# A change to a kernel

A Trainium2 kernel in raw Bass. Each change is traced through the code before it is run; then its result is given, and at the end why.

## The inputs

From the reference program:

~~~python
D_MODEL = 1024
BATCH = 1
SEQ = 1024
DEPTH = 1
DEC_BATCH = 1
DEC_SEQ = 256
PAST_LEN = 128
N_META = 16
HEAD_DIM = 64
N_HEADS = 8
N_KV_HEADS = 2
Q_PER_KV = N_HEADS // N_KV_HEADS
ATTN_W = N_HEADS * HEAD_DIM
KV_W = N_KV_HEADS * HEAD_DIM
REC_W = D_MODEL // 2
REC_BLOCKS = 8
REC_BW = REC_W // REC_BLOCKS
MIX_W = ATTN_W + REC_W
IN_COLS = ATTN_W + 2 * KV_W + 2 * REC_W
CONV_W = 4
CONV_LEFT = 2
RG_C = 8.0
WINDOW = 128
ATTN_BLK = 128
ROT_DIM = HEAD_DIM // 4
ROPE_THETA = 500000.0
N_GROUPS = 4
EXP_PER_GROUP = 8
N_EXPERTS = N_GROUPS * EXP_PER_GROUP
TOP_K = 2
D_EXPERT = D_MODEL // 2
MOE_BLK = 256
EPS = 1e-6
kernel_name = 'hymba_rglru_swa_hier_moe_encoder'
~~~

The reference program's inputs, by name, type and shape:

~~~text
x_prompt: float32 [1, 1024, 1024]
x_sample: float32 [1, 256, 1024]
meta_tokens: float32 [16, 1024]
ln_mix_g: float32 [1, 1024]
w_in: float32 [1, 1024, 1792]
conv_w: float32 [1, 4, 512]
conv_b: float32 [1, 512]
w_rgate_fwd: float32 [1, 8, 64, 64]
b_rgate_fwd: float32 [1, 512]
w_igate_fwd: float32 [1, 8, 64, 64]
b_igate_fwd: float32 [1, 512]
lam_fwd: float32 [1, 512]
w_rgate_bwd: float32 [1, 8, 64, 64]
b_rgate_bwd: float32 [1, 512]
w_igate_bwd: float32 [1, 8, 64, 64]
b_igate_bwd: float32 [1, 512]
lam_bwd: float32 [1, 512]
attn_sink: float32 [1, 8]
g_attn_out: float32 [1, 512]
g_rec_out: float32 [1, 512]
w_out: float32 [1, 1024, 1024]
ln_ffn_g: float32 [1, 1024]
w_router_grp: float32 [1, 1024, 4]
b_router_grp: float32 [1, 4]
w_router_exp: float32 [1, 1024, 32]
b_router_exp: float32 [1, 32]
w_exp_gate: float32 [1, 32, 1024, 512]
w_exp_up: float32 [1, 32, 1024, 512]
w_exp_down: float32 [1, 32, 512, 1024]
ln_final_g: float32 [1024]
~~~

## The kernel

This version passes the check below. Parts that the changes do not touch are left out, as marked.

~~~python
from contextlib import ExitStack, contextmanager
import numpy as np
import concourse.bass as bass
from concourse import mybir
F32 = mybir.dt.float32
F32R = mybir.dt.float32r
I32 = mybir.dt.int32
U32 = mybir.dt.uint32
ALU = mybir.AluOpType
ACT = mybir.ActivationFunctionType
AX = mybir.AxisListType
P = 128
D = 1024
META = 16
SEQS = (1024, 256)
REAL = sum(SEQS)
NB = REAL // P
COLS = META + REAL
KD = D // P
HEADS = 8
HD = 64
ATTN = HEADS * HD
REC = 512
FT = REC // P
FTILES = 14
NCH = 3
CH = COLS // NCH
BANK = 512
EXP = 32
FE = 512
EPS = 1e-6
NEG = -1e30
RING = 2
WIN = 3 * P
KEYS = WIN + META
# ... lines 36 to 46 left out
ROWS = REAL + P
ROUT = 40
def done(t):
# ... lines 50 to 56 left out
        def sem(name):
            made.append(ctx.enter_context(nc.semaphore(name)))
            return made[-1]
# ... lines 60 to 65 left out
def encoder(nc, a, out):
    top = ExitStack()
    with top:
        def sem(name):
            return top.enter_context(nc.semaphore(name))
        def dram(name, shape, dt):
            return nc.dram_tensor(name, shape, dt, kind="Internal").ap()
        h2_dram = dram("h2_dram", [ROWS, D], F32)
# ... lines 74 to 78 left out
        def keep(name, shape, dt=F32):
            return top.enter_context(nc.sbuf_tensor(name, shape, dt))
# ... lines 81 to 84 left out
        with ExitStack() as mixer:
            at = {}
            def mk(name, shape, dt=F32):
                at[name] = -(-nc.sbuf_base // 32) * 32
                return mixer.enter_context(nc.sbuf_tensor(name, shape, dt))
# ... lines 90 to 102 left out
            ps = mixer.enter_context(nc.psum_tensor("ps", [P, 8, BANK], F32))
# ... lines 104 to 106 left out
            last = mix(nc, mixer, sem, block, at, ps, a, (k_pre, v_pre), q_pre, rec, rstd_rec, wo_hi, wo_lo, k_dram, v_tok, v_meta,
                       ident, eps_t, iota_e, counts, h2_dram, u_dram, list_dram)
            make_table, store_table = plan(nc, mixer, sem, block, planned, counts, table_dram)
            experts(nc, mixer, sem, block, at, ps, a, last, ident, eps_t, table, table_in, make_table, store_table, list_dram, u_dram, h2_dram, late_dram, out)
def project(nc, sem, a, feat, k_pre, v_pre, ident, eps_t, iota_e, list_dram, h2_dram, u_dram, late_dram):
    with ExitStack() as ctx:
        def sb(name, shape, dt=F32):
            return ctx.enter_context(nc.sbuf_tensor(name, shape, dt))
        XT = FT
        xr = sb("xr", [P, FT, XRW])
        h_hi = sb("h_hi", [P, KD, COLS], F32R)
        h_lo = sb("h_lo", [P, KD, COLS], F32R)
# ... lines 119 to 136 left out
        ssq = [sb(f"ssq{s}", [P, 1]) for s in range(RING)]
        rms = [sb(f"rms{s}", [P, 1]) for s in range(RING)]
        rstd = [sb(f"rstd{s}", [P, 1]) for s in range(RING)]
        ps = ctx.enter_context(nc.psum_tensor("pj", [P, 8, BANK], F32))
# ... lines 141 to 156 left out
        x_turned = sem("x_turned")
# ... lines 158 to 182 left out
        def rows(t):
# ... lines 184 to 193 left out
        def _(sp):
            sp.dma_start(ident[:, :], a["ident"]).then_inc(consts_in, 16)
            sp.dma_start(g_bc, a["ln_mix_g"][0].partition_broadcast(P)).then_inc(consts_in, 16)
            def load_x(t, s):
                sp.wait_ge(xn_done, free(t))
                src = a["meta"] if isinstance(t, int) and t == 0 else a["x"][bass.ds(t * P - P, P), :]
                sp.dma_start(x_in[s][0:rows(t), :], src).then_inc(x_arrived[s], 16)
# ... lines 201 to 207 left out
            sp.dma_start(h2_dram[REAL:ROWS, :], zeros).then_inc(fill_dma, 16)
# ... lines 209 to 228 left out
        def _(pool):
# ... lines 230 to 233 left out
            pool.iota(spare, pattern=[[0, 2 * LINE]], base=REAL, channel_multiplier=1).then_inc(fills, 1)
        @block.scalar
        def _(act):
# ... lines 237 to 242 left out
            def norm(t, s, round_):
                n = rows(t)
                act.wait_ge(x_arrived[s], 16 * (round_ + 1))
                act.wait_ge(x_turned, free(t))
                act.activation(xn[s][0:n, :], x_in[s][0:n, :], ACT.Square, accum_out=ssq[s][0:n, :]).then_inc(squared, 1)
                act.wait_ge(squared, t + 1)
                act.activation(rms[s][0:n, :], ssq[s][0:n, :], ACT.Sqrt, bias=eps_t[0:n, :], scale=1.0 / D).then_inc(rms_done, 1)
            def hi(t, s):
                n = rows(t)
                act.wait_ge(x_turned, done(t))
                act.activation(h_hi[:, :, bass.ds(col(t), n)],
                               tr[s].rearrange("p b (k c) -> p (b k) c", c=P)[:, :, 0:n], ACT.Copy).then_inc(h_hi_done, 1)
            def split_w(f, s, round_):
# ... lines 256 to 260 left out
                act.activation(w_hi[s][:, :, :], w_raw[s][:, :, :], ACT.Copy).then_inc(w_hi_done, 1)
            def evacuate(f, s, c, put):
                act.wait_ge(proj_done, NCH * f + c + 1 + 2 * NCH)
                put(ps[:, (NCH * s + c) % 2, :], c).then_inc(proj_out, 1)
# ... lines 265 to 296 left out
            for c in range(NCH):
                for f in range(2):
                    n = 2 * c + f
                    act.wait_ge(proj_done, n + 1 + 2 * NCH)
                    put_xr(f)(ps[:, FIRST_BANKS[c][f], :], c).then_inc(proj_out, 1)
# ... lines 302 to 345 left out
        def _(dve):
# ... lines 347 to 355 left out
            def norm(t, s):
                n = rows(t)
                dve.wait_ge(rms_done, t + 1)
                dve.reciprocal(rstd[s][0:n, :], rms[s][0:n, :]).then_inc(rstd_done, 1)
                dve.wait_ge(rstd_done, t + 1)
                dve.scalar_tensor_tensor(out=xn[s][0:n, :], in0=x_in[s][0:n, :], scalar=rstd[s][0:n, :],
                                         in1=g_bc[0:n, :], op0=ALU.mult, op1=ALU.mult).then_inc(xn_done, 1)
            def lo(t, s):
                n = rows(t)
                dve.wait_ge(h_hi_done, done(t))
                dst = bass.ds(col(t), n)
                dve.tensor_tensor(h_lo[:, :, dst], tr[s].rearrange("p b (k c) -> p (b k) c", c=P)[:, :, 0:n],
                                  h_hi[:, :, dst].bitcast(F32), ALU.subtract).then_inc(h_lo_done, 1)
            def split_w(f, s):
                dve.wait_ge(w_hi_done, done(f))
                dve.tensor_tensor(w_lo[s][:, :, :], w_raw[s][:, :, :], w_hi[s][:, :, :].bitcast(F32),
                                  ALU.subtract).then_inc(w_lo_done, 1)
# ... lines 373 to 422 left out
            dve.wait_ge(conv_done, FT + 1)
# ... lines 424 to 454 left out
        def _(pe):
            pe.sem_inc(x_turned, RING)
# ... lines 457 to 459 left out
            def turn(t, s):
                n = rows(t)
                pe.wait_ge(xn_done, done(t))
                pe.wait_ge(h_lo_done, free(t))
                for k in range(KD):
                    mm = pe.transpose(tr[s][:, k // 4, (k % 4) * P:(k % 4) * P + n], xn[s][0:n, k * P:(k + 1) * P],
                                      ident[0:n, 0:n])
                mm.then_inc(x_turned, 1)
            def third(s, c, bank, ks=range(KD)):
                cols = slice(c * CH, (c + 1) * CH)
                for k in ks:
                    for n, (w, h) in enumerate(((w_hi, h_hi), (w_hi, h_lo), (w_lo, h_hi))):
                        mm = pe.matmul(ps[:, bank, 0:CH], w[s][:, k, :], h[:, k, cols],
                                       start=(k == 0 and n == 0), stop=(k == KD - 1 and n == 2))
                if ks[-1] == KD - 1:
                    mm.then_inc(proj_done, 1)
            def tile(f, s):
                pe.wait_ge(w_lo_done, done(f))
# ... lines 478 to 480 left out
            def gate_products(k, d):
                pe.wait_ge(gates_in, 16 * k + 16)
                pe.wait_ge(conv_done, k + 2)
                for bank, g, read in ((ps_r, 2 * d, r_done), (ps_i, 2 * d + 1, i_done)):
                    pe.wait_ge(read, 2 * k + d + 1)
                    for c in range(3):
                        n = min(BANK, RW - c * BANK)
                        mm = pe.matmul(bank[:, c, 0:n], gates[:, g, :], one(xr, k, c * BANK, c * BANK + n),
                                       start=True, stop=True)
                    mm.then_inc(gates_done, 1)
# ... lines 491 to 493 left out
            for c in range(NCH):
                for f in range(2):
                    for ks in (range(0, KD // 2), range(KD // 2, KD)):
# ... lines 497 to 499 left out
                        pe.wait_ge(h_lo_done, done(LAST_ROWS[c]))
                        pe.wait_ge(w_lo_done, done(f))
# ... lines 502 to 511 left out
def keys(nc, sem, a, k_pre, v_pre, yg, k_dram, v_tok, v_meta, wo_hi, wo_lo, rstd_rec, ident, eps_t):
    with ExitStack() as ctx:
        def sb(name, shape, dt=F32):
            return ctx.enter_context(nc.sbuf_tensor(name, shape, dt))
# ... lines 516 to 520 left out
        k_hi = sb("k_hi", [P, META + P + REAL + P], F32R)
        k_lo = sb("k_lo", [P, META + P + REAL + P], F32R)
        k_sin = sin
        v_small = sb("v_small", [META, P])
        square = sb("square", [P, FT, REAL])
        g_out = sb("g_out", [P, KD])
        wo_raw = sb("wo_raw", [P, KD, D])
        rms_r = sb("rms_r", [P, NB])
        ssq_r = sb("ssq_r", [P, NB])
        ps_k = ctx.enter_context(nc.psum_tensor("ps_k", [P, 3, BANK], F32))
        ps_v = ctx.enter_context(nc.psum_tensor("ps_v", [P, 3, BANK], F32))
        ps_s = ctx.enter_context(nc.psum_tensor("ps_s", [P, BANK], F32))
        ps_m = ctx.enter_context(nc.psum_tensor("ps_m", [P, BANK], F32))
# ... lines 534 to 554 left out
        columns = ((slice(0, META), slice(0, META)), (slice(META + P, META + P + REAL), slice(META, COLS)))
        block = ctx.enter_context(nc.Block())
        @block.sync
        def _(sp):
# ... lines 559 to 571 left out
            for part, (k, done) in enumerate(((k_hi, k_hi_done), (k_lo, k_lo_done))):
                sp.wait_ge(done, 1)
                for g in range(2):
                    for rows in (slice(0, HD), slice(HD, P)):
                        sp.dma_start(k_dram[rows, g, part, :].bitcast(F32), k[g * HD:(g + 1) * HD, :].bitcast(F32)).then_inc(k_stored, 16)
# ... lines 577 to 579 left out
        def _(pool):
            pool.memset(v_meta[:, :], 0.0).then_inc(cleared, 1)
            pool.memset(ones[:, :], 1.0).then_inc(cleared, 1)
            for t in (k_hi, k_lo):
                for lo in (META, META + P + REAL):
# ... lines 585 to 590 left out
        def _(pe):
            pe.transpose(ps_m[0:META, 0:P], v_pre[:, 0:META], ident[:, :]).then_inc(v_turned, 1)
            for b in range(NB):
                mm = pe.transpose(ps_v[:, b // 4, (b % 4) * P:(b % 4 + 1) * P],
                                  v_pre[:, META + b * P:META + (b + 1) * P], ident[:, :])
            mm.then_inc(v_turned, 1)
            pe.wait_ge(swap_in, 16)
            for c in range(NCH):
                mm = pe.matmul(ps_k[:, c, 0:CH], swap[:, :], k_pre[:, c * CH:(c + 1) * CH], start=True, stop=True)
            mm.then_inc(k_swapped, 1)
            pe.wait_ge(cleared, 4)
            for ft in range(FT):
                pe.wait_ge(sq_done, ft + 1)
                for b in range(NB):
                    n = ft * NB + b
                    mm = pe.matmul(ps_s[:, n:n + 1], square[:, ft, b * P:(b + 1) * P], ones[:, :], start=True, stop=True)
            mm.then_inc(ss_done, 1)
        @block.scalar
        def _(act):
            act.wait_ge(v_turned, 1)
            act.activation(v_small[:, :], ps_m[0:META, 0:P], ACT.Copy).then_inc(v_out, 1)
            act.wait_ge(v_turned, 2)
            act.activation(v_tok[:, P:(NB + 1) * P], ps_v[:, :, :].rearrange("p b c -> p (b c)")[:, 0:REAL], ACT.Copy)
            for ft in range(FT):
                act.activation(square[:, ft, :], yg[:, ft, META:COLS], ACT.Square).then_inc(sq_done, 1)
            act.wait_ge(k_summed, 1)
            for dst, src in columns:
                ins = act.activation(k_hi[:, dst], k_cos[:, src], ACT.Copy)
            ins.then_inc(k_hi_done, 1)
            act.wait_ge(g_out_in, 16)
            for k in range(KD):
                act.wait_ge(wo_in[k], 16)
                act.activation(wo_hi[:, k, :], wo_raw[:, k, :], ACT.Copy, scale=g_out[:, k:k + 1]).then_inc(wo_hi_done, 1)
# ... lines 624 to 626 left out
        def _(dve):
# ... lines 628 to 636 left out
            for dst, src in columns:
                ins = dve.tensor_tensor(k_lo[:, dst], k_cos[:, src], k_hi[:, dst].bitcast(F32), ALU.subtract)
            ins.then_inc(k_lo_done, 1)
            for k in range(KD):
                if k == KD // 2:
                    dve.wait_ge(ss_done, 1)
                    dve.tensor_reduce(ssq_r[:, :], ps_s[:, 0:FT * NB].rearrange("p (f b) -> p b f", b=NB), AX.X,
                                      ALU.add).then_inc(ss_summed, 1)
                dve.wait_ge(wo_hi_done, k + 1)
                dve.scalar_tensor_tensor(out=wo_lo[:, k, :], in0=wo_raw[:, k, :], scalar=g_out[:, k:k + 1],
                                         in1=wo_hi[:, k, :].bitcast(F32), op0=ALU.mult, op1=ALU.subtract)
# ... lines 648 to 650 left out
def mix(nc, ctx, sem, block, at, ps, a, spare, q_pre, rec, rstd_rec, w_hi, w_lo, k_dram, v_tok, v_meta, ident, eps_t, iota_e,
        counts, h2_dram, u_dram, list_dram):
    def sb(name, shape, dt=F32):
        at[name] = -(-nc.sbuf_base // 32) * 32
        return ctx.enter_context(nc.sbuf_tensor(name, shape, dt))
# ... lines 656 to 667 left out
    a_hi = sb("a_hi", [P, FT, P], F32R)
    a_lo = sb("a_lo", [P, FT, P], F32R)
    r_hi = sb("rec_hi", [P, FT, P], F32R)
    r_lo = sb("rec_lo", [P, FT, P], F32R)
    xh = [sb(f"xh{s}", [P, D]) for s in range(RING)]
    g_ffn = sb("g_ffn", [P, D])
# ... lines 674 to 677 left out
    before = sb("before_sb", [P, P])
# ... lines 679 to 681 left out
    u = spare[0][:, 0:D]
# ... lines 683 to 697 left out
    u_t = spare[1][:, 0:D].rearrange("p (k c) -> p k c", c=P)
# ... lines 699 to 722 left out
    ps_sc = [ps[:, s, :] for s in range(2)]
    ps_t = [ps[:, 2 + s, :] for s in range(2)]
    ps_y = [ps[:, 4 + s, :] for s in range(2)]
    ps_o = ps[:, 6, :]
    ps_x = ps[:, 7, :]
    waited = sem("m_waited")
# ... lines 729 to 789 left out
    CHUNK = 4 * FE
    places = dict(w_gate=at["feat"] + FT * COLS * 4, w_up=at["k_win00"], w_down=at["k_win00"] + 2 * CHUNK * 4)
# ... lines 792 to 794 left out
    def take_waits(eng):
        eng.sem_inc(waited, 1)
    def run(eng, step, peeled=2):
# ... lines 798 to 809 left out
    group_rows = ((slice(0, HD), slice(0, 4)), (slice(HD, P), slice(4, 8)))
# ... lines 811 to 814 left out
    def half(i):
        return slice(i * BANK, (i + 1) * BANK)
    @block.sync
    def _(sp):
        def tables(t, s):
            sp.dma_start(mask[s][:, :], a["masks"][bass.ds(t, 1), :, :].rearrange("o p c -> (o p) c")).then_inc(tables_in[s], 16)
            sp.dma_start(cos[s][:, :], a["cos"][:, bass.ds(META + t * P, P)]).then_inc(tables_in[s], 16)
            sp.dma_start(sin[s][:, :], a["sin"][:, bass.ds(META + t * P, P)]).then_inc(tables_in[s], 16)
        def load_x(t, s):
            sp.dma_start(xh[s][:, :], a["x"][bass.ds(t * P, P), :]).then_inc(x_in[s], 16)
        def swap_q(t):
            for own, other in ROTATED:
                sp.dma_start(q_alt[own:own + TURN, :].rearrange("p (h c) -> p h c", c=P),
                             q_pre[other:other + TURN, :, bass.ds(META + t * P, P)]).then_inc(q_swapped, 16)
# ... lines 829 to 854 left out
        def outer(b, s):
            if isinstance(b, int) and b == NB - 1:
                sp.wait_ge(y_read, 4 * b + 6)
                sp.dma_start(h2_dram[b * P:b * P + P, :], xh[s][:, :]).then_inc(h2_out, 16)
                sp.wait_ge(u_done, b + 1)
            else:
                sp.wait_ge(u_done, b + 1)
                sp.dma_start(h2_dram[bass.ds(b * P, P), :], xh[s][:, :]).then_inc(h2_out, 16)
            sp.dma_start(u_dram[bass.ds(b * P, P), :], u[:, :]).then_inc(u_out, 16)
# ... lines 864 to 886 left out
    def _(pool):
        def keys(s, dst, src, done):
            for g in range(2):
                pool.dma_start(k_win[s][g][:, :, dst], k_dram[:, g, :, src]).then_inc(done, 16)
        def window(t, s):
# ... lines 892 to 894 left out
            keys(s, slice(0, WIN), bass.ds(META + t * P, WIN), keys_in[s])
# ... lines 896 to 902 left out
        def rope_cos(t, s):
            pool.wait_ge(tables_in[s], tables_of(t, s))
            pool.wait_ge(q_lo_done, t + 1)
            pool.tensor_tensor(q_cos[:, :].rearrange("p (h c) -> p h c", c=P), q_pre[:, :, bass.ds(META + t * P, P)],
                               cos[s][:, :].unsqueeze(1).to_broadcast([P, 4, P]), ALU.mult).then_inc(q_cos_done, 1)
        def attn(t, s):
# ... lines 909 to 916 left out
            pool.tensor_tensor(r_lo[:, :, :], rec[:, :, bass.ds(t * P, P)], r_hi[:, :, :].bitcast(F32),
                               ALU.subtract).then_inc(r_lo_done, 1)
        def place(b, s):
# ... lines 920 to 922 left out
            for j in range(2):
                pool.tensor_copy(entry[j][s][:, 0:1].bitcast(I32), token[:, bass.ds(b, 1)]).then_inc(token_done, 1)
# ... lines 925 to 927 left out
            for j in range(2):
                pool.indirect_dma_start(list_dram, bass.IndirectOffsetOnAxis(ap=addr[s][:, j:j + 1], axis=0),
# ... lines 930 to 937 left out
        for s in range(RING):
            keys(s, slice(WIN, KEYS), slice(0, META), k_meta_in[s])
        run(pool, step)
    @block.tensor
    def _(pe):
        pe.sem_inc(av_done, 1)
        pe.sem_inc(logits_done, 1)
        def scores(t, s, heads):
# ... lines 946 to 950 left out
            for h in heads:
                pe.wait_ge(scaled, HEADS * t + h + 1)
                for part in range(2):
                    mm = pe.matmul(ps_sc[h % 2][:, 0:KEYS], q_parts[:, h, :], k_win[s][h // 4][:, part, :],
                                   start=(part == 0), stop=(part == 1))
                mm.then_inc(scored, 1)
        def turn_probs(t, heads):
            for h in heads:
# ... lines 959 to 961 left out
                for j in range(3):
                    mm = pe.transpose(ps_t[h % 2][:, j * P:(j + 1) * P], probs[:, h, j * P:(j + 1) * P], ident[:, :])
                mm.then_inc(turned, 1)
# ... lines 965 to 968 left out
        def times_v(t):
            pe.wait_ge(meta_out, t + 1)
            pe.matmul(ps_o[:, :], meta_t[:, :], v_meta[:, :], start=True, stop=False, skip_group_check=True)
            for h in range(HEADS):
                pe.wait_ge(pt_out, HEADS * t + h + 3)
                for j in range(3):
                    last = h == HEADS - 1 and j == 2
                    mm = pe.matmul(ps_o[:, h * HD:(h + 1) * HD], probs_t[:, h, j * P:(j + 1) * P],
                                   v_tok[:, bass.ds(t * P + j * P + (h // 4) * HD, HD)], start=False, stop=last,
                                   skip_group_check=True)
            mm.then_inc(av_done, 1)
        def turn_u(b, i, s):
# ... lines 981 to 983 left out
            for k in range(4):
                mm = pe.transpose(ps_t[1 - i][:, k * P:(k + 1) * P], xh[s][:, (4 * i + k) * P:(4 * i + k + 1) * P], ident[:, :])
            mm.then_inc(u_turned, 1)
        def route(b):
# ... lines 988 to 991 left out
            for k in range(KD):
                if k % 4 == 0:
                    pe.wait_ge(u_t_out, 2 * b + 3 + k // 4)
                mm = pe.matmul(ps_x[:, 0:ROUT], u_t[:, k, :], router[:, k, :], start=(k == 0), stop=(k == KD - 1))
            mm.then_inc(logits_done, 1)
        def turn_attn(b):
            pe.wait_ge(ao_done, b + 2)
            for k in range(FT):
                mm = pe.transpose(ps_t[0][:, k * P:(k + 1) * P], attn_o[:, k * P:(k + 1) * P], ident[:, :])
            mm.then_inc(ao_turned, 1)
        def out_product(b, part, i, ks=range(FT)):
            x_hi, x_lo, k0 = ((r_hi, r_lo, FT), (a_hi, a_lo, 0))[part]
# ... lines 1004 to 1008 left out
            for k in ks:
                for n, (x, w) in enumerate(((x_hi, w_hi), (x_hi, w_lo), (x_lo, w_hi))):
                    mm = pe.matmul(ps_y[i][:, :], x[:, k, :], w[:, k0 + k, half(i)],
                                   start=(k == 0 and n == 0), stop=(k == FT - 1 and n == 2))
            if ks[-1] == FT - 1:
                mm.then_inc(y_done, 1)
# ... lines 1015 to 1063 left out
    def _(act):
# ... lines 1065 to 1071 left out
        def sink_and_rec(t):
# ... lines 1073 to 1077 left out
            act.activation(r_hi[:, :, :], rec[:, :, bass.ds(t * P, P)], ACT.Copy).then_inc(r_hi_done, 1)
        def probs_out(t, heads):
            for h in heads:
# ... lines 1081 to 1083 left out
                act.activation(probs_t[:, h, :], ps_t[h % 2][:, 0:WIN], ACT.Copy).then_inc(pt_out, 1)
        def meta_copy(t):
            act.wait_ge(meta_turned, t + 1)
            act.activation(meta_t[:, :], ps_o[:, 0:P], ACT.Copy).then_inc(meta_out, 1)
        def u_out_of_psum(b, i):
            act.wait_ge(logits_done, b + 1)
            act.wait_ge(u_turned, 2 * b + i + 1)
            act.activation(u_t[:, 4 * i:4 * i + 4, :], ps_t[1 - i][:, :].rearrange("p (k c) -> p k c", c=P), ACT.Copy
# ... lines 1092 to 1097 left out
        def q_split(t):
            act.wait_ge(q_summed, t + 1)
            act.wait_ge(scored, HEADS * t) if not isinstance(t, int) or t > 0 else None
            for rows, heads in group_rows:
                ins = act.activation(q_parts[rows, heads, :], q_cos[rows, :].rearrange("p (h c) -> p h c", c=P), ACT.Copy)
# ... lines 1103 to 1112 left out
        def attn_split(b):
            act.wait_ge(y_done, 4 * b) if not isinstance(b, int) or b > 0 else None
            act.wait_ge(ao_turned, b + 1)
            act.activation(a_hi[:, :, :], ps_t[0][:, :].rearrange("p (k c) -> p k c", c=P), ACT.Copy).then_inc(a_hi_done, 1)
        def h2_rms(b, s):
# ... lines 1118 to 1124 left out
            act.activation(rms_h[:, :], ssq_h[:, :], ACT.Sqrt, bias=eps_t[:, :], scale=1.0 / D).then_inc(rms_h_done, 1)
# ... lines 1126 to 1156 left out
    def _(dve):
# ... lines 1158 to 1172 left out
        def split_q(t):
            dve.wait_ge(q_hi_done, t + 1)
            for (own, heads), (other, _) in (group_rows, group_rows[::-1]):
                ins = dve.tensor_tensor(q_parts[other, heads, :], q_cos[own, :].rearrange("p (h c) -> p h c", c=P),
                                        q_parts[own, heads, :].bitcast(F32), ALU.subtract)
# ... lines 1178 to 1203 left out
        def route(b):
# ... lines 1205 to 1224 left out
            then(dve.tensor_tensor(ediff[:, :], etop[:, 1:2], etop[:, 0:1], ALU.subtract))
# ... lines 1226 to 1245 left out
        def attn_split(b):
            dve.wait_ge(a_hi_done, b + 1)
            dve.wait_ge(y_done, 4 * b) if not isinstance(b, int) or b > 0 else None
            dve.tensor_tensor(a_lo[:, :, :], ps_t[0][:, :].rearrange("p (k c) -> p k c", c=P), a_hi[:, :, :].bitcast(F32),
                              ALU.subtract).then_inc(a_lo_done, 1)
# ... lines 1251 to 1254 left out
        def residual(b, s, part, i):
# ... lines 1256 to 1260 left out
            factor = rstd_rec[:, bass.ds(b, 1)] if part == 0 else rstd_a[:, 0:1]
            dve.wait_ge(y_done, 4 * b + 2 * part + i + 1)
            dve.scalar_tensor_tensor(out=xh[s][:, half(i)], in0=ps_y[i][:, :], scalar=factor, in1=xh[s][:, half(i)],
# ... lines 1264 to 1344 left out
            if t is not None and has_next(t):
                split_q(t + 1)
        rope_q(0, 0)
        split_q(0)
        dve.wait_ge(sink_in, 16)
        dve.wait_ge(cleared, 4)
        run(dve, step)
# ... lines 1352 to 1358 stand in the diff
    ones = sb("p_ones", [P, EXP])
    n_col = sb("n_col", [P, 1])
    table = sb("table", [1, MAXBLK * FIELDS], I32)
    set_up = sem("p_set_up")
    table_in = sem("p_table_in")
    @block.gpsimd
    def _(pool):
# ... lines 1366 to 1369 left out
def plan(nc, ctx, sem, block, planned, counts, table_dram):
    ones, n_col, set_up, table, table_in = planned
    def sb(name, shape, dt=F32):
        return ctx.enter_context(nc.sbuf_tensor(name, shape, dt))
# ... lines 1374 to 1386 left out
    def make_table(dve):
# ... lines 1388 to 1402 left out
        then(dve.tensor_tensor(offset[:, :], n_col[:, :], n_blocks[:, :], ALU.subtract))
# ... lines 1404 to 1419 left out
def experts(nc, ctx, sem, block, at, ps, a, last, ident, eps_t, table, table_in, make_table, store_table, list_dram, u_dram, h2_dram, late_dram, out):
    KG, KDN = 4, 2
    CHUNK = KG * FE
    raws, raw_in, mixed = last
    def sb(name, shape, dt=F32):
        return ctx.enter_context(nc.sbuf_tensor(name, shape, dt))
    def over(name, shape, offset, dt=F32):
# ... lines 1427 to 1429 left out
    yg_at, q_at, window_at = at["feat"], at["feat"] + FT * COLS * 4, at["k_win00"]
    raw_g, raw_u, raw_d = (raws[w] for w in ("w_gate", "w_up", "w_down"))
    g_hi, g_lo = chunks("g_hi", at["wo_hi"]), chunks("g_lo", at["wo_hi"] + 2 * CHUNK * 4)
    u_hi, u_lo = chunks("u_hi", at["wo_lo"]), chunks("u_lo", at["wo_lo"] + 2 * CHUNK * 4)
    d_hi, d_lo = chunks("d_hi", window_at + 4 * CHUNK * 4), chunks("d_lo", yg_at)
    z_late = over("z_late", [P, D], window_at + 6 * CHUNK * 4)[:, :]
    x = over("ex", [P, D], yg_at + 2 * CHUNK * 4)
    lists = over("lists", [P, LINE, 2], q_at + 2 * CHUNK * 4, I32)
    x_hi = over("ex_hi", [P, KD, P], at["g_ffn"], F32R)
    x_lo = over("ex_lo", [P, KD, P], at["v_pre"], F32R)
    y = over("y_sb", [P, D], at["k_pre"])
    silu = over("silu", [P, FE], at["a_hi"])
    hid = over("hid", [P, FE], at["a_lo"])
# ... lines 1443 to 1462 stand in the diff
    g_arrived, u_arrived, d_arrived = (raw_in[w] for w in ("w_gate", "w_up", "w_down"))
    g_hi_done, u_hi_done, d_hi_done = sem("e_g_hi_done"), sem("e_u_hi_done"), sem("e_d_hi_done")
    g_lo_done, u_lo_done, d_lo_done = sem("e_g_lo_done"), sem("e_u_lo_done"), sem("e_d_lo_done")
    g_used, u_used, d_used = sem("e_g_used"), sem("e_u_used"), sem("e_d_used")
    lists_in = sem("e_lists_in")
    first_listed = sem("e_first_listed")
    x0_turned = sem("e_x0_turned")
# ... lines 1470 to 1473 left out
    y_listed = sem("e_y_listed")
    x_in = sem("e_x_in")
    x_turned = sem("e_x_turned")
    x_hi_done = sem("e_x_hi_done")
    x_lo_done = sem("e_x_lo_done")
    silu_done = sem("e_silu_done")
    hid_done = sem("e_hid_done")
    hid_turned = sem("e_hid_turned")
    h_hi_done = sem("e_h_hi_done")
    h_lo_done = sem("e_h_lo_done")
# ... lines 1484 to 1490 stand in the diff
    normed = sem("c_normed")
    stored = sem("c_stored")
# ... lines 1493 to 1503 stand in the diff
    ups = (raw_u, u_hi, u_lo, u_arrived, u_hi_done, u_lo_done, u_used)
    downs = (raw_d, d_hi, d_lo, d_arrived, d_hi_done, d_lo_done, d_used)
    def field(eng, n, c, top):
        at = FIELDS * n + c
        where = slice(at, at + 1) if isinstance(n, int) else bass.ds(at, 1)
        return eng.value_load(table[0:1, where], min_val=0, max_val=top)
    def is_new(eng, m):
# ... lines 1511 to 1514 left out
    def _(sp):
        def load(weights, k, e, c, kind):
            raw, arrived = kind[0], kind[3]
            src = weights[bass.ds(e, 1), :, :].rearrange("o (c p k) f -> c p (o k f)", p=P, k=k)[c]
            sp.dma_start(raw[c][:, :], src).then_inc(arrived[c], 16)
        def load_new(m, weights, k, kind):
            e, new = field(sp, m, 0, EXP - 1), is_new(sp, m)
            lo_done, arrived = kind[5], kind[3]
            for c in range(2):
                sp.wait_ge(lo_done, 2 * m - 1 + c)
                sp.sem_inc(waited_sp, 1)
# ... lines 1526 to 1538 left out
        sp.sem_inc(waited_sp, 1)
        load_new(1, a["w_gate"], KG, gates)
        load_new(1, a["w_up"], KG, ups)
        load_new(2, a["w_gate"], KG, gates)
        load_new(2, a["w_up"], KG, ups)
        load_new(1, a["w_down"], KDN, downs)
        sp.dma_start(g_final[:, :], a["ln_final_g"][0].partition_broadcast(P)).then_inc(g_in, 16)
        most = blocks_less_2(sp)
        with sp.Fori(0, most - 1) as i:
# ... lines 1548 to 1566 stand in the diff
        sp.wait_ge(stored, 16 * NB)
    @block.gpsimd
    def _(pool):
        def copy_list(m, dst, done):
            if isinstance(m, int) and m == 0:
                pool.tensor_copy(dst[:, :], lists[:, 0, :]).then_inc(done, 1)
                return
            col = field(pool, m, 1, LINE - BLKS)
            pool.tensor_copy(dst[:, :], lists[:, bass.ds(col, 1), :].rearrange("p o c -> p (o c)")).then_inc(done, 1)
        def gather(m):
            if isinstance(m, int) and m == 0:
                pool.wait_ge(first_listed, 16)
            else:
                pool.wait_ge(x_in, 16 * m)
                pool.wait_ge(x_turned, m)
                pool.sem_inc(waited, 1)
                copy_list(m, ix_x, x_listed)
                pool.wait_ge(x_listed, m)
            pool.sem_inc(waited, 1)
            pool.indirect_dma_start(x[:, :], None, u_dram, bass.IndirectOffsetOnAxis(ap=ix_x[:, 0:1], axis=0),
                                    bounds_check=REAL - 1, oob_is_err=False).then_inc(x_in, 16)
        def list_y(m):
            if not isinstance(m, int) or m > 0:
                pool.wait_ge(y_added, 16 * m)
                pool.sem_inc(waited, 1)
            copy_list(m, ix_y, y_listed)
        def add_to_h2(m):
            pool.wait_ge(y_out, m + 2)
            pool.sem_inc(waited, 1)
            pool.indirect_dma_start(h2_dram, bass.IndirectOffsetOnAxis(ap=ix_y[:, 0:1], axis=0), y[:, :], None,
                                    compute_op=ALU.add).then_inc(y_added, 16)
# ... lines 1598 to 1604 left out
        list_y(0)
        pool.wait_ge(table_in, 16)
        for m in range(1, 3):
            gather(m)
        most = blocks_less_2(pool)
        with pool.Fori(0, most - 1) as i:
            gather(i + 3)
            add_to_h2(i)
# ... lines 1613 to 1623 stand in the diff
        pool.indirect_dma_start(late_dram, bass.IndirectOffsetOnAxis(ap=ix_a[:, 0:1], axis=0), y[:, :], None).then_inc(late_out, 16)
# ... lines 1625 to 1640 stand in the diff
        pe.sem_inc(y_out, 1)
        pe.sem_inc(h_lo_done, 1)
        def turn_x(m):
            pe.wait_ge(x_in, 16 * m + 16)
            if not isinstance(m, int) or m > 0:
                pe.wait_ge(x_lo_done, m)
            for c in range(2):
                for k in range(KG):
                    mm = pe.transpose(ps_x[:, c, k * P:(k + 1) * P], x[:, c * FE + k:(c + 1) * FE:KG], ident[:, :])
                if c == 0 and isinstance(m, int) and m == 0:
                    mm.then_inc(x0_turned, 1)
            mm.then_inc(x_turned, 1)
        def product(ps, n, kind):
            hi, lo, lo_done, used = kind[1], kind[2], kind[5], kind[6]
            for c in range(2):
# ... lines 1656 to 1658 left out
                for k in range(KG):
                    for j, (xs, w) in enumerate(((x_hi, hi), (x_hi, lo), (x_lo, hi))):
                        mm = pe.matmul(ps[:, :], xs[:, c * KG + k, :], w[c][:, k * FE:(k + 1) * FE],
                                       start=(c == 0 and k == 0 and j == 0), stop=(c == 1 and k == KG - 1 and j == 2))
                mm.then_inc(used, 1)
# ... lines 1664 to 1669 left out
            if not isinstance(n, int) or n > 0:
                pe.wait_ge(hid_done, n)
            product(ps_u, n, ups)
        def turn_hid(m):
            pe.wait_ge(hid_done, m + 1)
            pe.wait_ge(h_lo_done, m + 1)
            for c in range(2):
                for k in range(KDN):
# ... lines 1678 to 1694 stand in the diff
        gate(0)
        up(0)
        turn_x(1)
        pe.wait_ge(table_in, 16)
        most = blocks_less_2(pe)
        with pe.Fori(0, most) as i:
            gate(i + 1)
# ... lines 1702 to 1714 stand in the diff
            raw, hi, arrived, hi_done, used = kind[0], kind[1], kind[3], kind[4], kind[6]
            for c in range(2):
                act.wait_ge(arrived[c], 16 * m + 16)
                if not isinstance(m, int) or m > 0:
                    act.wait_ge(used, 2 * m - 1 + c)
                act.activation(hi[c][:, :], raw[c][:, :], ACT.Copy).then_inc(hi_done, 1)
        def split_new(m, kind):
            arrived, hi_done = kind[3], kind[4]
# ... lines 1723 to 1730 left out
        def x_split(m):
            act.wait_ge(x_turned, m + 1)
            act.activation(x_hi[:, :, :], ps_x[:, :, :].rearrange("p b (k c) -> p (b k) c", c=P), ACT.Copy).then_inc(x_hi_done, 1)
# ... lines 1734 to 1738 left out
        def hid_split(m):
            act.wait_ge(hid_turned, m + 1)
            act.activation(h_hi[:, :, :], ps_h[:, :].rearrange("p (k c) -> p k c", c=P), ACT.Copy).then_inc(h_hi_done, 1)
        def y_from_psum(m, ix):
            act.wait_ge(d_used, 2 * m + 2)
            if ix is ix_y:
                act.wait_ge(y_listed, m + 1)
            else:
                act.wait_ge(tail_listed, 2)
                act.wait_ge(y_added, 16 * m)
            act.activation(y[:, :], ps_y[:, :, :].rearrange("p b c -> p (b c)"), ACT.Copy,
                           scale=ix[:, 1:2].bitcast(F32)).then_inc(y_out, 1)
# ... lines 1751 to 1755 left out
        act.activation(x_hi[:, 0:KG, :], ps_x[:, 0, :].rearrange("p (k c) -> p k c", c=P), ACT.Copy).then_inc(x0_hi_done, 1)
        act.wait_ge(x_turned, 1)
        act.activation(x_hi[:, KG:KD, :], ps_x[:, 1, :].rearrange("p (k c) -> p k c", c=P), ACT.Copy).then_inc(x_hi_done, 1)
# ... lines 1759 to 1764 left out
        most = blocks_less_2(act)
        with act.Fori(0, most) as i:
            silu_of(i + 1)
            hid_split(i)
# ... lines 1769 to 1771 left out
            y_from_psum(i, ix_y)
            split_new(i + 1, downs)
        def root(b):
            act.wait_ge(squared, b + 1)
            act.activation(rms[:, b:b + 1], ssq[:, b:b + 1], ACT.Sqrt, bias=eps_t[:, :], scale=1.0 / D).then_inc(rms_done, 1)
        def square_of(b, rows):
            act.wait_ge(squared, b) if b else None
# ... lines 1779 to 1802 stand in the diff
            raw, hi, lo, hi_done, lo_done = kind[0], kind[1], kind[2], kind[4], kind[5]
            for c in range(2):
                dve.wait_ge(hi_done, 2 * m + c + 1)
                dve.tensor_tensor(lo[c][:, :], raw[c][:, :], hi[c][:, :].bitcast(F32), ALU.subtract).then_inc(lo_done, 1)
        def split_new(m, kind):
            hi_done, lo_done = kind[4], kind[5]
            new = is_new(dve, m)
# ... lines 1810 to 1816 left out
        def x_split(m):
            dve.wait_ge(x_hi_done, m + 1)
            dve.tensor_tensor(x_lo[:, :, :], ps_x[:, :, :].rearrange("p b (k c) -> p (b k) c", c=P),
                              x_hi[:, :, :].bitcast(F32), ALU.subtract).then_inc(x_lo_done, 1)
        def hidden(n):
            dve.wait_ge(u_used, 2 * n + 2)
            dve.wait_ge(silu_done, n + 1)
            if not isinstance(n, int) or n > 0:
                dve.wait_ge(hid_turned, n)
            dve.tensor_tensor(hid[:, :], ps_u[:, :], silu[:, :], ALU.mult).then_inc(hid_done, 1)
        def hid_split(m):
            dve.wait_ge(h_hi_done, m + 1)
            dve.tensor_tensor(h_lo[:, :, :], ps_h[:, :].rearrange("p (k c) -> p k c", c=P), h_hi[:, :, :].bitcast(F32),
                              ALU.subtract).then_inc(h_lo_done, 1)
# ... lines 1831 to 1833 left out
        dve.tensor_tensor(x_lo[:, 0:KG, :], ps_x[:, 0, :].rearrange("p (k c) -> p k c", c=P), x_hi[:, 0:KG, :].bitcast(F32),
                          ALU.subtract).then_inc(x0_lo_done, 1)
        dve.wait_ge(x_hi_done, 1)
        dve.tensor_tensor(x_lo[:, KG:KD, :], ps_x[:, 1, :].rearrange("p (k c) -> p k c", c=P), x_hi[:, KG:KD, :].bitcast(F32),
                          ALU.subtract).then_inc(x_lo_done, 1)
# ... lines 1839 to 1842 left out
        hidden(0)
        x_split(1)
        split_new(1, ups)
        most = blocks_less_2(dve)
        with dve.Fori(0, most) as i:
            hid_split(i)
            split_new(i + 2, gates)
            hidden(i + 1)
# ... lines 1851 to 1853 left out
        def last_down(c):
            dve.wait_ge(l_hi_done, c + 1)
            dve.tensor_tensor(g_lo[c][:, :], raw_d[c][:, :], g_hi[c][:, :].bitcast(F32), ALU.subtract).then_inc(l_lo_done, 1)
        def norm(b, rows):
            dve.wait_ge(rms_done, b + 1)
            dve.reciprocal(rstd[:, b:b + 1], rms[:, b:b + 1]).then_inc(rstd_done, 1)
            dve.wait_ge(rstd_done, b + 1)
# ... lines 1861 to 1890 stand in the diff
        w = w.reshape(KD, P, -1)
        q = [np.r_[h * HD:(h + 1) * HD, (h + 4) * HD:(h + 5) * HD] for h in range(4)]
        k, v, *rec = (np.arange(c, c + P) for c in range(ATTN, w.shape[2], P))
        cols = [*rec, *q, k, v]
        return np.stack([w[:, :, c].transpose(1, 0, 2) for c in cols])
    def per_feature(v):
        return v.reshape(FT, P).T
    gates = np.zeros((FT, P, 4, P), f)
    for g, name in enumerate(("w_rgate_fwd", "w_igate_fwd", "w_rgate_bwd", "w_igate_bwd")):
        for ft in range(FT):
# ... lines 1901 to 1904 left out
    router = np.zeros((D, ROUT), f)
# ... lines 1906 to 1923 left out
    last = (SEQS[0] // P - 1, NB - 1)
# ... lines 1925 to 1928 left out
    before = (np.arange(P)[:, None] < np.arange(P)[None, :]).astype(f)
    return {
# ... lines 1931 to 1935 left out
        "vecs": np.stack([per_feature(v) for v in vecs], axis=2),
        "sink": i["attn_sink"],
        "g_out": np.stack([i["g_attn_out"][0].reshape(FT, P), i["g_rec_out"][0].reshape(FT, P)]).reshape(KD, P).T.copy(),
        "w_out": i["w_out"][0].reshape(KD, P, D).transpose(1, 0, 2),
# ... lines 1940 to 1954 left out
def kernel(**inputs):
# ... lines 1956 to 1961 left out
    out = nc.dram_tensor("out", (REAL, D), F32, kind="ExternalOutput").ap()
    encoder(nc, a, out)
    got = run(nc, [{f"in_{n}": v for n, v in arrays.items()}], core_ids=[0]).results[0]["out"]
    return got[0:SEQS[0]][None], got[SEQS[0]:REAL][None]
~~~

## The check

Each version is built for the chip and then run in the instruction-level simulator with its race detector on. The run must end, and the outputs must be finite and agree with the reference within bounds. A version can fail by a data race, a semaphore race, a deadlock, NaN or inf, wrong values, a read of memory that it has not written, or a refusal by the build. The simulator fills memory that was never written with NaN and refuses most reads of bytes that still belong to an earlier tile.

## Change 1, to the kernel above

~~~diff
--- before.py
+++ after.py
@@ -1352,7 +1352,6 @@
     return raws, raw_in, dict(y_done=y_done, y_read=y_read, u_out=u_out, u_done=u_done, h2_out=h2_out, listed=listed, r_lo_done=r_lo_done,
                               logits_done=logits_done, u_t_out=u_t_out)
 PLAN_STEPS = 17
-EARLY = 4
 def plan_tensors(nc, ctx, sem, block):
     def sb(name, shape, dt=F32):
         return ctx.enter_context(nc.sbuf_tensor(name, shape, dt))
@@ -1443,20 +1442,24 @@
     h_hi = over("hid_hi", [P, FT, P], at["rec_hi"], F32R)
     h_lo = over("hid_lo", [P, FT, P], at["rec_lo"], F32R)
     g_final = over("g_final", [P, D], at["attn_o"])
-    z = [t[:, i * D:(i + 1) * D] for t in (*raw_g, *raw_u) for i in range(2)]
+    z = [t[:, i * D:(i + 1) * D] for t in raw_g for i in range(2)]
     z += [over(f"cz{s}", [P, D], at[f"xh{s}"])[:, :] for s in range(2)]
+    z += [t[:, i * D:(i + 1) * D] for t in raw_u for i in range(2)]
+    z_c = x[:, :]
+    l_hi, l_lo = x_hi[:, 0:FT, :], x_lo[:, 0:FT, :]
     z_a = over("z_a", [P, D], at["v_tok"])[:, :]
     z_b = over("z_b", [P, D], at["v_tok"] + D * 4)[:, :]
     ix_x = sb("ix_x", [P, 2], I32)
     ix_y = sb("ix_y", [P, 2], I32)
     ix_a = sb("ix_a", [P, 2], I32)
     ix_b = sb("ix_b", [P, 2], I32)
-    ssq = sb("c_ssq", [P, NB + 2])
-    rms = sb("c_rms", [P, NB + 2])
-    rstd = sb("c_rstd", [P, NB + 2])
+    ssq = sb("c_ssq", [P, NB + 3])
+    rms = sb("c_rms", [P, NB + 3])
+    rstd = sb("c_rstd", [P, NB + 3])
     ps_g, ps_u = ps[:, 0, :], ps[:, 1, :]
     ps_x, ps_y = ps[:, 2:4, :], ps[:, 4:6, :]
     ps_h = ps[:, 6, :]
+    ps_l = ps[:, 0:2, :]
     square = ps_x.rearrange("p b c -> p (b c)")
     waited = sem("e_waited")
     waited_sp = sem("e_waited_sp")
@@ -1484,7 +1487,7 @@
     y_out = sem("e_y_out")
     y_added = sem("e_y_added")
     g_in = sem("c_g_in")
-    z_in = [sem(f"c_z_in{b}") for b in range(NB)]
+    z_in = [sem(f"c_z_in{b}") for b in range(NB // 2)]
     squared = sem("c_squared")
     rms_done = sem("c_rms_done")
     rstd_done = sem("c_rstd_done")
@@ -1493,11 +1496,13 @@
     tail_listed = sem("e_tail_listed")
     a_in = sem("c_a_in")
     b_in = sem("c_b_in")
+    c_in = sem("c_c_in")
+    lh_hi_done = sem("e_lh_hi_done")
+    lh_lo_done = sem("e_lh_lo_done")
     summed = sem("c_summed")
     late_out = sem("c_late_out")
     late_in = sem("c_late_in")
-    a_stored = sem("c_a_stored")
-    b_stored = sem("c_b_stored")
+    late_stored = sem("c_late_stored")
     l_hi_done = sem("e_l_hi_done")
     l_lo_done = sem("e_l_lo_done")
     gates = (raw_g, g_hi, g_lo, g_arrived, g_hi_done, g_lo_done, g_used)
@@ -1548,19 +1553,21 @@
             load_new(i + 3, a["w_gate"], KG, gates)
             load_new(i + 3, a["w_up"], KG, ups)
             load_new(i + 2, a["w_down"], KDN, downs)
+        sp.wait_ge(g_lo_done, 2 * most + 4)
+        sp.sem_inc(waited_sp, 1)
+        sp.wait_ge(y_listed, most)
+        sp.sem_inc(waited_sp, 1)
+        for b in range(6):
+            sp.dma_start(z[b], h2_dram[b * P:(b + 1) * P, :]).then_inc(z_in[b // 2], 16)
+        sp.wait_ge(u_lo_done, 2 * most + 4)
+        sp.sem_inc(waited_sp, 1)
+        for b in range(6, NB):
+            sp.dma_start(z[b], h2_dram[b * P:(b + 1) * P, :]).then_inc(z_in[b // 2], 16)
         last = field(sp, most + 1, 0, EXP - 1)
         for c in range(2):
             sp.wait_ge(d_lo_done, 2 * most + 1 + c)
             sp.sem_inc(waited_sp, 1)
             load(a["w_down"], KDN, last, c, downs)
-        sp.wait_ge(g_lo_done, 2 * most + 4)
-        sp.sem_inc(waited_sp, 1)
-        sp.wait_ge(u_lo_done, 2 * most + 4)
-        sp.sem_inc(waited_sp, 1)
-        sp.wait_ge(y_added, 16 * most)
-        sp.sem_inc(waited_sp, 1)
-        for b in range(NB):
-            sp.dma_start(z[b], h2_dram[b * P:(b + 1) * P, :]).then_inc(z_in[b], 16)
         for b in range(NB):
             sp.wait_ge(normed, b + 1)
             sp.dma_start(out[b * P:(b + 1) * P, :], z[b]).then_inc(stored, 16)
@@ -1613,11 +1620,15 @@
             list_y(i + 1)
         copy_list(most, ix_a, tail_listed)
         copy_list(most + 1, ix_b, tail_listed)
+        for pair in range(NB // 2):
+            pool.wait_ge(z_in[pair], 32)
         add_to_h2(most - 1)
         pool.wait_ge(tail_listed, 2)
         pool.wait_ge(y_added, 16 * most)
         pool.sem_inc(waited, 1)
-        for ix, rows, done in ((ix_a, z_a, a_in), (ix_b, z_b, b_in)):
+        pool.wait_ge(x_turned, most + 2)
+        pool.sem_inc(waited, 1)
+        for ix, rows, done in ((ix_a, z_a, a_in), (ix_b, z_b, b_in), (ix_y, z_c, c_in)):
             pool.indirect_dma_start(rows, None, h2_dram, bass.IndirectOffsetOnAxis(ap=ix[:, 0:1], axis=0)).then_inc(done, 16)
         pool.wait_ge(y_out, most + 2)
         pool.sem_inc(waited, 1)
@@ -1625,16 +1636,12 @@
         pool.wait_ge(late_out, 16)
         pool.indirect_dma_start(z_late, None, late_dram, bass.IndirectOffsetOnAxis(ap=ix_b[:, 0:1], axis=0)).then_inc(late_in, 16)
         pool.wait_ge(stored, 16 * NB)
-        pool.wait_ge(normed, NB + 1)
-        pool.sem_inc(waited, 1)
-        pool.indirect_dma_start(out, bass.IndirectOffsetOnAxis(ap=ix_a[:, 0:1], axis=0), z_a, None,
-                                bounds_check=REAL - 1, oob_is_err=False).then_inc(a_stored, 16)
-        pool.wait_ge(a_stored, 16)
-        pool.wait_ge(normed, NB + 2)
-        pool.sem_inc(waited, 1)
-        pool.indirect_dma_start(out, bass.IndirectOffsetOnAxis(ap=ix_b[:, 0:1], axis=0), z_b, None,
-                                bounds_check=REAL - 1, oob_is_err=False).then_inc(b_stored, 16)
-        pool.wait_ge(b_stored, 16)
+        for i, (ix, rows) in enumerate(((ix_y, z_c), (ix_a, z_a), (ix_b, z_b))):
+            pool.wait_ge(normed, NB + 1 + i)
+            pool.sem_inc(waited, 1)
+            pool.indirect_dma_start(out, bass.IndirectOffsetOnAxis(ap=ix[:, 0:1], axis=0), rows, None,
+                                    bounds_check=REAL - 1, oob_is_err=False).then_inc(late_stored, 16)
+            pool.wait_ge(late_stored, 16 * i + 16)
         pool.sem_inc(waited, 1)
     @block.tensor
     def _(pe):
@@ -1678,17 +1685,28 @@
                     mm = pe.transpose(ps_h[:, (c * KDN + k) * P:(c * KDN + k + 1) * P],
                                       hid[:, c * 2 * P + k:(c + 1) * 2 * P:KDN], ident[:, :])
             mm.then_inc(hid_turned, 1)
-        def down(m, ready, need, his, los):
+        def down_half(c, ps_out, hs, ls, his, los):
+            for k in range(KDN):
+                for i in range(2):
+                    cols = slice(k * D + i * BANK, k * D + (i + 1) * BANK)
+                    for j, (h, w) in enumerate(((hs, his), (hs, los), (ls, his))):
+                        mm = pe.matmul(ps_out[:, i, :], h[:, c * KDN + k, :], w[c][:, cols],
+                                       start=(c == 0 and k == 0 and j == 0), stop=(c == 1 and k == KDN - 1 and j == 2))
+            return mm
+        def down(m, his, los, between=None):
             pe.wait_ge(h_lo_done, m + 2)
             pe.wait_ge(y_out, m + 1)
             for c in range(2):
-                pe.wait_ge(ready, need + c)
-                for k in range(KDN):
-                    for i in range(2):
-                        cols = slice(k * D + i * BANK, k * D + (i + 1) * BANK)
-                        for j, (h, w) in enumerate(((h_hi, his), (h_hi, los), (h_lo, his))):
-                            mm = pe.matmul(ps_y[:, i, :], h[:, c * KDN + k, :], w[c][:, cols],
-                                           start=(c == 0 and k == 0 and j == 0), stop=(c == 1 and k == KDN - 1 and j == 2))
+                if c == 1 and between is not None:
+                    turn_hid(between)
+                pe.wait_ge(d_lo_done, 2 * m + 1 + c)
+                mm = down_half(c, ps_y, h_hi, h_lo, his, los)
+                mm.then_inc(d_used, 1)
+        def last_down():
+            pe.wait_ge(lh_lo_done, 1)
+            for c in range(2):
+                pe.wait_ge(l_lo_done, c + 1)
+                mm = down_half(c, ps_l, l_hi, l_lo, g_hi, g_lo)
                 mm.then_inc(d_used, 1)
         pe.wait_ge(mixed["u_t_out"], 2 * NB + 2)
         turn_x(0)
@@ -1702,13 +1720,12 @@
             turn_hid(i)
             up(i + 1)
             turn_x(i + 2)
-            down(i, d_lo_done, 2 * i + 1, d_hi, d_lo)
+            down(i, d_hi, d_lo)
         gate(most + 1)
         turn_hid(most)
-        down(most, d_lo_done, 2 * most + 1, d_hi, d_lo)
         up(most + 1)
-        turn_hid(most + 1)
-        down(most + 1, l_lo_done, 1, g_hi, g_lo)
+        down(most, d_hi, d_lo, between=most + 1)
+        last_down()
     @block.scalar
     def _(act):
         def split(m, kind):
@@ -1779,24 +1796,32 @@
             act.activation(square[:, :], rows, ACT.Square, accum_out=ssq[:, b:b + 1]).then_inc(squared, 1)
             root(b)
         def square_z(b):
-            act.wait_ge(z_in[b], 16)
+            act.wait_ge(z_in[b // 2], 32)
             square_of(b, z[b])
+        hid_split(most)
+        for b in range(2):
+            square_z(b)
         silu_of(most + 1)
-        hid_split(most)
         for c in range(2):
             act.wait_ge(d_arrived[c], 16 * most + 32)
             act.wait_ge(g_used, 2 * most + 4)
             act.activation(g_hi[c][:, :], raw_d[c][:, :], ACT.Copy).then_inc(l_hi_done, 1)
+        for b in range(2, 6):
+            square_z(b)
+        act.wait_ge(hid_turned, most + 2)
+        act.wait_ge(u_used, 2 * most + 4)
+        act.activation(l_hi, ps_h[:, :].rearrange("p (k c) -> p k c", c=P), ACT.Copy).then_inc(lh_hi_done, 1)
+        for b in range(6, 8):
+            square_z(b)
         y_from_psum(most, ix_a)
-        for b in range(EARLY):
+        for b in range(8, NB):
             square_z(b)
-        hid_split(most + 1)
-        for b in range(EARLY, NB):
-            square_z(b)
+        act.wait_ge(c_in, 16)
+        square_of(NB, z_c)
         act.wait_ge(summed, 1)
-        square_of(NB, z_a)
+        square_of(NB + 1, z_a)
         act.wait_ge(summed, 3)
-        square_of(NB + 1, z_b)
+        square_of(NB + 2, z_b)
     @block.vector
     def _(dve):
         def split(m, kind):
@@ -1861,30 +1886,33 @@
             dve.scalar_tensor_tensor(out=rows, in0=rows, scalar=rstd[:, b:b + 1], in1=g_final[:, :],
                                      op0=ALU.mult, op1=ALU.mult).then_inc(normed, 1)
         hid_split(most)
+        dve.wait_ge(g_in, 16)
+        for b in range(2):
+            norm(b, z[b])
         last_down(0)
         last_down(1)
-        dve.wait_ge(g_in, 16)
-        for b in range(EARLY // 2):
+        hidden(most + 1)
+        for b in range(2, 5):
             norm(b, z[b])
-        hidden(most + 1)
-        for b in range(EARLY // 2, EARLY):
+        dve.wait_ge(lh_hi_done, 1)
+        dve.tensor_tensor(l_lo, ps_h[:, :].rearrange("p (k c) -> p k c", c=P), l_hi.bitcast(F32), ALU.subtract).then_inc(lh_lo_done, 1)
+        for b in range(5, 8):
             norm(b, z[b])
         dve.wait_ge(a_in, 16)
         dve.wait_ge(y_out, most + 2)
         dve.tensor_tensor(z_a, z_a, y[:, :], ALU.add).then_inc(summed, 1)
-        hid_split(most + 1)
-        for b in range(EARLY, NB - 1):
+        for b in range(8, NB):
             norm(b, z[b])
+        norm(NB, z_c)
+        norm(NB + 1, z_a)
         dve.wait_ge(late_in, 16)
         dve.wait_ge(b_in, 16)
         dve.tensor_tensor(z_b, z_b, z_late, ALU.add).then_inc(summed, 1)
         dve.wait_ge(summed, 2)
         dve.wait_ge(d_used, 2 * most + 4)
-        dve.scalar_tensor_tensor(out=z_b, in0=ps_y[:, :, :].rearrange("p b c -> p (b c)"), scalar=ix_b[:, 1:2].bitcast(F32),
+        dve.scalar_tensor_tensor(out=z_b, in0=ps_l.rearrange("p b c -> p (b c)"), scalar=ix_b[:, 1:2].bitcast(F32),
                                  in1=z_b, op0=ALU.mult, op1=ALU.add).then_inc(summed, 1)
-        norm(NB - 1, z[NB - 1])
-        norm(NB, z_a)
-        norm(NB + 1, z_b)
+        norm(NB + 2, z_b)
 def layouts(i):
     f = np.float32
     def feature_tiles(w):
~~~

### Trace

1. Hunks in order.
- `EARLY` goes. The `z` list becomes raw_g halves (0-3), cz0/cz1 (4-5), raw_u halves (6-9).
- New aliases: `z_c` on `x`, `l_hi`/`l_lo` on the first FT planes of `x_hi`/`x_lo`, and `ps_l` on banks 0-1. The stats tiles grow to NB+3 columns.
- `z_in` becomes five pair semaphores. `c_in`, `lh_hi_done`, `lh_lo_done` and `late_stored` are added; `a_stored` and `b_stored` go.
- SP: z loads are issued before the last w_down load, gated by `g_lo_done`, `y_listed` and `u_lo_done`.
- Pool: all `z_in` waits precede the add of block most-1. A third gather goes into `z_c`, and three ordered scatters go to `out`.
- PE: `down_half`, `down(..., between)` and `last_down` into `ps_l`.
- ACT and DVE: squares, norms and the last hidden split are reordered, and the z_c norm is added.

2. Names and shapes. `z` has 4+2+4 = 10 = NB entries, and pairs b//2 run 0..4. `EARLY` is removed from both printed users. `l_hi` is [P,4,P], the same shape as `ps_h` rearranged with c=P. `ps_l` is [P,2,512], and rearranged it is [P,1024], like z_b. The final DVE op has one PSUM tensor input; its scalar is SBUF. ACT and DVE write `l_hi`/`l_lo` in SBUF as F32R, as the former full splits did. NB+3 columns are 52 bytes against 48, so there is no space question.

3. Does SP read h2_dram while an add is writing it? `list_y(0)` gives y_listed 1. The loop trip i=0 runs `add_to_h2(0)`, then `list_y(1)`, which waits `y_added` 16 before copying. The last trip i=most-2 runs `list_y(most-1)` after `y_added` 16(most-1), giving y_listed = most. So `sp.wait_ge(y_listed, most)` means adds 0..most-2 have landed in full. The next writer is `add_to_h2(most - 1)`, which stands behind `pool.wait_ge(z_in[pair], 32)` for all five pairs. Each pair semaphore receives exactly two DMAs, so 32 is the full count of both. No overlap remains.

4. The z tiles now lack block most-1. Are those rows repaired? ix_y still holds list most-1, since no `list_y` follows. After `y_added` 16*most, rows ix_y are gathered into z_c. A token of block most-1 that is also in block most or most+1 is in z_a or z_b, both gathered from the same complete h2. The scatters run y, a, b, each awaited by `late_stored` 16, 32, 48, and all come after `stored` 16*NB. A token in ix_y and ix_a ends with z_a = h2 + y(most). A token in ix_b ends with z_b, including the late part. Padding indices are REAL+p from the iota; they lie inside ROWS for the gather and are dropped by `bounds_check` on the store. The values come out right.

5. Is `x` free for z_c? `turn_x(m)` leaves x_turned = m+1. The last loop trip i=most-1 runs `turn_x(most+1)`, so x_turned = most+2, the value Pool waits for. The last gather into x is gather(most+1), which that transpose had awaited. Closed by `pool.wait_ge(x_turned, most + 2)`.

6. Raw buffers. z[0..3] overwrites raw_g after g_lo_done 2*most+4, that is two chunks for each of most+2 blocks. z[6..9] overwrites raw_u after the same count of u_lo_done. Both lo splits follow the ACT hi splits. The xh tiles at z[4..5] are mixer storage; the printed lines order the stores out of them through the earlier pool chain, and the opening pool waits (1598-1604) are left out. The first add into h2_dram needs the mixer's h2 stores complete in any case, and y_listed = most follows it.

7. The square scratch is ps_x, banks 2-3. Square 0 now runs very early: could DVE still be reading ps_x in `x_split(most+1)`? z_in alone does not prove otherwise, since the gates split precedes that read in DVE's trip. But ACT first runs `hid_split(most)`, which waits hid_turned most+1. On PE, `turn_hid(most)` follows `gate(most + 1)`, whose products read x_lo of block most+1. The gate body's wait on x_lo is in left-out lines, but without it the matmul would read an unfinished x_lo. With it, hid_turned most+1 lies after x_lo_done most+2. PE's last write to those banks, turn_x(most+1), is earlier still. Moving `hid_split(most)` ahead of the squares supplies this order.

8. Can ACT's new order stall? hid_turned most+1 needs gate(most+1), which follows the loop and needs only its products, and hidden(most) and h_lo_done most+1, both products of the loop. Square 0 needs z_in[0], which needs g_lo_done and y_listed only. silu_of(most+1) then needs gate(most+1). d_arrived 16*most+32 needs SP to pass u_lo_done 2*most+4 and d_lo_done 2*most+2; both come from the DVE loop. No new tail action feeds back into these.

9. DVE: hid_split(most), norms 0 and 1 (rms 1, 2), last_down on l_hi_done 1 and 2, then hidden(most+1) on u_used 2*most+4. PE reaches up(most+1) before down(most), so that arrives. Norms 2..4 need squares up to 4; ACT does 2..5 before waiting for hid_turned most+2. PE supplies that inside down(most), after d_lo_done 2*most+1 and hid_done most+2. Then l_hi, l_lo and norms 5..7 with squares 6, 7. There is no cycle.

10. `down(most, between=most+1)`: h_lo_done most+2 is 1 plus splits 0..most, and y_out most+1 is 1 plus blocks 0..most-1. The transposes into bank 6 fall between the two halves of the groups in banks 4-5. The PSUM page gives a zero region as one bank by quadrants, so the partial sums keep their bits. ps_h was read by ACT and DVE in split(most), and `turn_hid` waits h_lo_done most+2, covering both. The second half still reads h_hi/h_lo, which nobody rewrites because the last split goes to l_hi/l_lo.

11. l_hi covers x_hi planes 0..3, last read by up(most+1). ACT waits `u_used, 2 * most + 4` first, and DVE follows by lh_hi_done. Banks 0-1: silu_of(most+1) read bank 0 and hidden(most+1) read bank 1; hidden waits silu_done. hid_done, hid_turned, lh_hi_done and lh_lo_done lead to `last_down`. It needs l_lo_done 1 and 2, and g_hi is rewritten only after g_used 2*most+4. d_used reaches 2*most+4, the count DVE waits for before reading ps_l.

12. y path. ACT's y_from_psum(most) waits y_added 16*most, hence Pool's add, hence all z_in. SP issues z[6..9] without waiting on ACT's tail. y_out most+2 then feeds Pool's late scatter and DVE's z_a sum; both read y. ACT continues with squares 8, 9, z_c on c_in, z_a on summed 1 and z_b on summed 3. DVE norms run 8, 9, NB, NB+1, then sums 2 and 3, then NB+2. The rms_done counts match in order, and DVE does summed 2 and 3 before waiting for the thirteenth root. normed NB+1, +2, +3 correspond to z_c, z_a, z_b as the scatter loop expects.

13. Weighing. No reached step shows a fault. The riskiest access is the early z read of h2_dram before the add of block most-1, closed by `pool.wait_ge(z_in[pair], 32)` and repaired by z_c. The next riskiest is the square scratch on ps_x, closed by ACT's wait on hid_turned, with one link in unprinted lines. The forecast is a pass, with residual doubt from those lines.

Verdict before the run: it passes the check (chance of passing: 83 in 100).

### Result

The version passed the check. It also gave the right result on a Trainium2 chip.

## Why change 1 passed

A near version failed with a data race:

~~~text
RaceCondition: Single-core race (core 0)
WRITE(h2_dram) without proper synchronization with prior op READ(h2_dram) that updates c_z_in0 to 16, but this WRITE only waited on c_z_in0 >= 0 since its last clear or decrement (12 increments before that are not counted). Both are SDMA packets (numbered per (queue, engine) ring, over the whole run, in the order their producers registered them): prior is packets on HWDGE queue of SP (qSPDynamicHW) engines 0,1,2,3,4,5,6,7,8,9,10,11,12,13,14,15 (#374 on engine 0); current is packet #111 on SWDGE queue 0 (qPoolDynamic) engine 0: different DMA queues, and nothing but a waited semaphore orders pac [cut]
[cut]
~~~

From that version to this one:

~~~diff
--- before.py
+++ after.py
@@ -1556,5 +1556,5 @@
         sp.wait_ge(g_lo_done, 2 * most + 4)
         sp.sem_inc(waited_sp, 1)
-        sp.wait_ge(y_added, 16 * (most - 1))
+        sp.wait_ge(y_listed, most)
         sp.sem_inc(waited_sp, 1)
         for b in range(6):
@@ -1621,4 +1621,6 @@
         copy_list(most, ix_a, tail_listed)
         copy_list(most + 1, ix_b, tail_listed)
+        for pair in range(NB // 2):
+            pool.wait_ge(z_in[pair], 32)
         add_to_h2(most - 1)
         pool.wait_ge(tail_listed, 2)
~~~

The easiest place to break is `h2_dram`. SP now loads all ten `z` tiles before block most-1 has been added, and Pool's `add_to_h2(most - 1)` rewrites rows of the same tensor.

The near version issued that add with no wait on the loads. Its message names exactly this pair: a WRITE of `h2_dram` on Pool's queue against a READ that updates `c_z_in0` to 16, with the write having waited on `c_z_in0 >= 0`. The message states the rule: across different DMA queues, nothing but a waited semaphore orders the packets.

Here `pool.wait_ge(z_in[pair], 32)` stands before the add for all five pairs. Each pair gets two loads of 16, so 32 means that both have landed.

In the other direction, `sp.wait_ge(y_listed, most)` keeps the loads behind adds 0 to most-2, because `list_y(most-1)` copies only after `y_added` reaches 16*(most-1). The near version waited on `y_added` for 16*(most-1) directly. Pool issues the next add only after `list_y(most-1)` has waited for that same count, so that add's increments could not stand in for those of adds 0 to most-2; the printed message does not fault this wait.

The rows that the early loads miss are gathered through `ix_y` into `z_c` after `y_added` reaches 16*most. They are stored after the plain stores and before `z_a` and `z_b`, so later values win.

The trace in hindsight. Step 3 decided the case: it counted y_listed to most and each pair semaphore to 32, the wait whose absence raced in the near version. Step 4 closed the stale rows by the gather into `z_c` and the y, a, b store order. The pass bears out, for the runs made, the two places that rested on unprinted lines: the link from `x_lo` to `gate(most + 1)` in step 7, which guards the square scratch, and the reuse of the xh tiles in step 6. The chip's right result agrees, but does not by itself prove either order.

To carry over. When loads of a DRAM tensor are moved ahead of a later accumulating DMA on another queue, check that the accumulate is ordered after every such load has landed, as here by waits for their full counts. Check too that the rows the loads now miss are read again after it and stored after the plain stores, but before any later values of the same rows.
